# Input projection: moving the low-half weight split of the later steps from the Pool engine to the Vector engine

A Trainium2 kernel in raw Bass, reviewed for correctness before it was run.

## The reference

~~~python
import math
import jax, jax.numpy as jnp
from jax import lax
import numpy as np
D_MODEL = 1024
BATCH = 1
SEQ = 1024
DEPTH = 2
CHUNK = 64
EPS = 1e-6
NEG = -1e30
N_EVEN = (DEPTH + 1) // 2
N_ODD = DEPTH // 2
SSD_HEADS = 16
SSD_HEAD_DIM = 64
SSD_INNER = SSD_HEADS * SSD_HEAD_DIM
SSD_GROUPS = 2
SSD_HPG = SSD_HEADS // SSD_GROUPS
SSD_STATE = 128
SSD_GN = SSD_GROUPS * SSD_STATE
SSD_XBC = SSD_INNER + 2 * SSD_GN
SSD_CONV = 4
ML_HEADS = 4
ML_QK_DIM = 128
ML_V_DIM = 256
ML_QK = ML_HEADS * ML_QK_DIM
ML_INNER = ML_HEADS * ML_V_DIM
ML_CONV = 4
DA_HEADS = 8
DA_QK_DIM = 64
DA_V_DIM = 2 * DA_QK_DIM
DA_QK = DA_HEADS * 2 * DA_QK_DIM
DA_INNER = DA_HEADS * DA_V_DIM
Q_BLOCK = 128
ALIBI_SLOPES = tuple(2.0 ** (-8.0 * (h + 1) / DA_HEADS) for h in range(DA_HEADS))
AB_SIZES = (SSD_INNER, SSD_XBC, SSD_HEADS, ML_INNER, ML_QK, ML_QK, ML_INNER, ML_HEADS, ML_HEADS, ML_INNER)
AB_SPLITS = tuple(int(s) for s in np.cumsum(AB_SIZES)[:-1])
AB_COLS = int(sum(AB_SIZES))
AB_OUT = SSD_INNER + ML_INNER
C_SIZES = (DA_QK, DA_QK, DA_INNER, DA_INNER)
C_SPLITS = tuple(int(s) for s in np.cumsum(C_SIZES)[:-1])
C_COLS = int(sum(C_SIZES))
kernel_name = 'hybrid_ssd_mlstm_diffattn_chunk_causal'
def _f32(a):
    return a.astype(jnp.float32)
def _rms(x):
    return x * lax.rsqrt(jnp.mean(x * x, axis=-1, keepdims=True) + EPS)
def _rmsnorm(x, g):
    xf = _f32(x)
    return (_rms(xf) * _f32(g)).astype(x.dtype)
def _causal_conv(x, w, b):
    k = w.shape[0]
    c = x.shape[-1]
    y = lax.conv_general_dilated(x, w[:, None, :], window_strides=(1,), padding=[(k - 1, 0)],
                                 dimension_numbers=('NWC', 'WIO', 'NWC'), feature_group_count=c)
    return y + b
def _ssd(xbc, dt_raw, z, conv_w, conv_b, dt_bias, a_log, d_skip, norm_g):
    bsz, seqlen, _ = xbc.shape
    nc = seqlen // CHUNK
    xbc = jax.nn.silu(_causal_conv(xbc, conv_w, conv_b))
    xs, bm, cm = jnp.split(xbc, [SSD_INNER, SSD_INNER + SSD_GN], axis=-1)
    xs = xs.reshape(bsz, nc, CHUNK, SSD_GROUPS, SSD_HPG, SSD_HEAD_DIM)
    bm = bm.reshape(bsz, nc, CHUNK, SSD_GROUPS, SSD_STATE)
    cm = cm.reshape(bsz, nc, CHUNK, SSD_GROUPS, SSD_STATE)
    dt = jax.nn.softplus(dt_raw + dt_bias).reshape(bsz, nc, CHUNK, SSD_GROUPS, SSD_HPG)
    a = -jnp.exp(a_log).reshape(SSD_GROUPS, SSD_HPG)
    a_cs = jnp.cumsum(dt * a, axis=2)
    xdt = xs * dt[..., None]
    causal = jnp.tril(jnp.ones((CHUNK, CHUNK), dtype=bool))[None, None, :, :, None, None]
    seg = a_cs[:, :, :, None] - a_cs[:, :, None, :]
    decay = jnp.where(causal, jnp.exp(jnp.where(causal, seg, 0.0)), 0.0)
    cb = jnp.einsum('bclgn,bcsgn->bclsg', cm, bm)
    y_diag = jnp.einsum('bclsg,bclsgr,bcsgrp->bclgrp', cb, decay, xdt)
    def step(state, inp):
        xdt_c, b_c, c_c, acs_c = inp
        y_off = jnp.einsum('blgn,bgrpn->blgrp', c_c, state) * jnp.exp(acs_c)[..., None]
        to_end = jnp.exp(acs_c[:, -1:] - acs_c)
        new_state = state * jnp.exp(acs_c[:, -1])[..., None, None] + \
            jnp.einsum('blgn,blgr,blgrp->bgrpn', b_c, to_end, xdt_c)
        return new_state, y_off
    state0 = jnp.zeros((bsz, SSD_GROUPS, SSD_HPG, SSD_HEAD_DIM, SSD_STATE), jnp.float32)
    mv = lambda t: jnp.moveaxis(t, 1, 0)
    _, y_off = lax.scan(step, state0, (mv(xdt), mv(bm), mv(cm), mv(a_cs)))
    y = y_diag + jnp.moveaxis(y_off, 0, 1) + xs * d_skip.reshape(SSD_GROUPS, SSD_HPG)[:, :, None]
    y = y.reshape(bsz, seqlen, SSD_INNER) * jax.nn.silu(z)
    yg = _rms(y.reshape(bsz, seqlen, SSD_GROUPS, SSD_INNER // SSD_GROUPS))
    return yg.reshape(bsz, seqlen, SSD_INNER) * norm_g
def _mlstm(q, k, v, i_raw, f_raw, o_raw, z, conv_w, conv_b, i_bias, f_bias, norm_g):
    bsz, seqlen, _ = v.shape
    nc = seqlen // CHUNK
    qk = jax.nn.silu(_causal_conv(jnp.concatenate([q, k], axis=-1), conv_w, conv_b))
    q, k = jnp.split(qk, 2, axis=-1)
    q = q.reshape(bsz, nc, CHUNK, ML_HEADS, ML_QK_DIM)
    k = k.reshape(bsz, nc, CHUNK, ML_HEADS, ML_QK_DIM) * (ML_QK_DIM ** -0.5)
    v = v.reshape(bsz, nc, CHUNK, ML_HEADS, ML_V_DIM)
    ig = (i_raw + i_bias).reshape(bsz, nc, CHUNK, ML_HEADS)
    bcum = jnp.cumsum(jax.nn.log_sigmoid(f_raw + f_bias).reshape(bsz, nc, CHUNK, ML_HEADS), axis=2)
    causal = jnp.tril(jnp.ones((CHUNK, CHUNK), dtype=bool))[None, :, :, None]
    def step(carry, inp):
        c_mem, n_mem, m_prev = carry
        q_c, k_c, v_c, ig_c, b_c = inp
        d_log = jnp.where(causal, b_c[:, :, None] - b_c[:, None, :] + ig_c[:, None, :], NEG)
        inter_log = b_c + m_prev[:, None]
        m_t = jnp.maximum(inter_log, jnp.max(d_log, axis=2))
        w_intra = jnp.exp(d_log - m_t[:, :, None])
        w_inter = jnp.exp(inter_log - m_t)
        s = jnp.einsum('bthd,bshd->btsh', q_c, k_c) * w_intra
        num = jnp.einsum('btsh,bshv->bthv', s, v_c) + \
            w_inter[..., None] * jnp.einsum('bthd,bhdv->bthv', q_c, c_mem)
        den = jnp.sum(s, axis=2) + w_inter * jnp.einsum('bthd,bhd->bth', q_c, n_mem)
        h = num / jnp.maximum(jnp.abs(den), jnp.exp(-m_t))[..., None]
        b_end = b_c[:, -1]
        g_log = b_end[:, None] - b_c + ig_c
        m_new = jnp.maximum(b_end + m_prev, jnp.max(g_log, axis=1))
        g = jnp.exp(g_log - m_new[:, None])
        dec = jnp.exp(b_end + m_prev - m_new)
        c_new = dec[..., None, None] * c_mem + jnp.einsum('bsh,bshd,bshv->bhdv', g, k_c, v_c)
        n_new = dec[..., None] * n_mem + jnp.einsum('bsh,bshd->bhd', g, k_c)
        return (c_new, n_new, m_new), h
    carry0 = (jnp.zeros((bsz, ML_HEADS, ML_QK_DIM, ML_V_DIM), jnp.float32),
              jnp.zeros((bsz, ML_HEADS, ML_QK_DIM), jnp.float32),
              jnp.zeros((bsz, ML_HEADS), jnp.float32))
    mv = lambda t: jnp.moveaxis(t, 1, 0)
    _, h = lax.scan(step, carry0, (mv(q), mv(k), mv(v), mv(ig), mv(bcum)))
    h = jnp.moveaxis(h, 0, 1).reshape(bsz, seqlen, ML_HEADS, ML_V_DIM)
    h = h * jax.nn.sigmoid(o_raw).reshape(bsz, seqlen, ML_HEADS, ML_V_DIM)
    h = _rms(h).reshape(bsz, seqlen, ML_INNER) * norm_g
    return h * jax.nn.silu(z)
def _diff_attn(q, k, v, z, lam_q1, lam_k1, lam_q2, lam_k2, subln_g, lambda_init):
    bsz, seqlen, _ = q.shape
    q = q.reshape(bsz, seqlen, DA_HEADS, 2, DA_QK_DIM)
    k = k.reshape(bsz, seqlen, DA_HEADS, 2, DA_QK_DIM)
    v = v.reshape(bsz, seqlen, DA_HEADS, DA_V_DIM)
    lam = jnp.exp(jnp.sum(lam_q1 * lam_k1)) - jnp.exp(jnp.sum(lam_q2 * lam_k2)) + lambda_init
    slopes = jnp.asarray(ALIBI_SLOPES, jnp.float32)
    key_pos = jnp.arange(seqlen)
    key_chunk = key_pos // CHUNK
    nb = seqlen // Q_BLOCK
    qb = jnp.moveaxis(q.reshape(bsz, nb, Q_BLOCK, DA_HEADS, 2, DA_QK_DIM), 1, 0)
    scale = DA_QK_DIM ** -0.5
    def block(args):
        q_blk, blk = args
        q_pos = blk * Q_BLOCK + jnp.arange(Q_BLOCK)
        s = jnp.einsum('bqhjd,bkhjd->bhjqk', q_blk, k) * scale
        dist = jnp.abs(q_pos[:, None] - key_pos[None, :]).astype(jnp.float32)
        allowed = key_chunk[None, :] <= (q_pos // CHUNK)[:, None]
        s = s - (slopes[:, None, None] * dist)[None, :, None]
        p = jax.nn.softmax(jnp.where(allowed, s, -jnp.inf), axis=-1)
        a = p[:, :, 0] - lam * p[:, :, 1]
        return jnp.einsum('bhqk,bkhv->bqhv', a, v)
    o = lax.map(block, (qb, jnp.arange(nb)))
    o = jnp.moveaxis(o, 0, 1).reshape(bsz, seqlen, DA_HEADS, DA_V_DIM)
    o = _rms(o) * subln_g * (1.0 - lambda_init)
    return o.reshape(bsz, seqlen, DA_INNER) * jax.nn.silu(z)
def setup_inputs(seed: int = 0) -> dict:
    key = jax.random.key(seed)
    ks = jax.random.split(key, 24)
    nrm = lambda k, shape, sc: jax.random.normal(k, shape, jnp.float32) * sc
    u = jax.random.uniform(ks[5], (N_EVEN, SSD_HEADS), jnp.float32)
    dt0 = jnp.exp(u * (math.log(0.1) - math.log(0.001)) + math.log(0.001))
    return {
        'x': nrm(ks[0], (BATCH, SEQ, D_MODEL), 1.0),
        'ab_norm_g': 1.0 + nrm(ks[1], (N_EVEN, D_MODEL), 0.02),
        'ab_w_in': nrm(ks[2], (N_EVEN, D_MODEL, AB_COLS), D_MODEL ** -0.5),
        'ab_ssd_conv_w': nrm(ks[3], (N_EVEN, SSD_CONV, SSD_XBC), SSD_CONV ** -0.5),
        'ab_ssd_conv_b': nrm(ks[4], (N_EVEN, SSD_XBC), 0.01),
        'ab_dt_bias': dt0 + jnp.log(-jnp.expm1(-dt0)),
        'ab_a_log': jnp.log(jax.random.uniform(ks[6], (N_EVEN, SSD_HEADS), jnp.float32, 1.0, 16.0)),
        'ab_d_skip': 1.0 + nrm(ks[7], (N_EVEN, SSD_HEADS), 0.1),
        'ab_ssd_norm_g': 1.0 + nrm(ks[8], (N_EVEN, SSD_INNER), 0.02),
        'ab_ml_conv_w': nrm(ks[9], (N_EVEN, ML_CONV, 2 * ML_QK), ML_CONV ** -0.5),
        'ab_ml_conv_b': nrm(ks[10], (N_EVEN, 2 * ML_QK), 0.01),
        'ab_i_bias': nrm(ks[11], (N_EVEN, ML_HEADS), 0.1),
        'ab_f_bias': jnp.linspace(3.0, 6.0, ML_HEADS, dtype=jnp.float32)[None] + nrm(ks[12], (N_EVEN, ML_HEADS), 0.1),
        'ab_ml_norm_g': 1.0 + nrm(ks[13], (N_EVEN, ML_INNER), 0.02),
        'ab_w_out': nrm(ks[14], (N_EVEN, AB_OUT, D_MODEL), AB_OUT ** -0.5),
        'c_norm_g': 1.0 + nrm(ks[15], (N_ODD, D_MODEL), 0.02),
        'c_w_in': nrm(ks[16], (N_ODD, D_MODEL, C_COLS), D_MODEL ** -0.5),
        'c_lam_q1': nrm(ks[17], (N_ODD, DA_QK_DIM), 0.1),
        'c_lam_k1': nrm(ks[18], (N_ODD, DA_QK_DIM), 0.1),
        'c_lam_q2': nrm(ks[19], (N_ODD, DA_QK_DIM), 0.1),
        'c_lam_k2': nrm(ks[20], (N_ODD, DA_QK_DIM), 0.1),
        'c_subln_g': 1.0 + nrm(ks[21], (N_ODD, DA_V_DIM), 0.02),
        'c_w_out': nrm(ks[22], (N_ODD, DA_INNER, D_MODEL), DA_INNER ** -0.5),
        'final_norm_g': 1.0 + nrm(ks[23], (D_MODEL,), 0.02),
    }
def reference(x, ab_norm_g, ab_w_in, ab_ssd_conv_w, ab_ssd_conv_b, ab_dt_bias, ab_a_log, ab_d_skip,
              ab_ssd_norm_g, ab_ml_conv_w, ab_ml_conv_b, ab_i_bias, ab_f_bias, ab_ml_norm_g, ab_w_out,
              c_norm_g, c_w_in, c_lam_q1, c_lam_k1, c_lam_q2, c_lam_k2, c_subln_g, c_w_out,
              final_norm_g):
    for layer in range(DEPTH):
        if layer % 2 == 0:
            i = layer // 2
            h = _f32(_rmsnorm(x, ab_norm_g[i]))
            proj = h @ _f32(ab_w_in[i])
            z_a, xbc, dt_raw, z_b, q, k, v, ig, fg, og = jnp.split(proj, AB_SPLITS, axis=-1)
            y_a = _ssd(xbc, dt_raw, z_a, _f32(ab_ssd_conv_w[i]), _f32(ab_ssd_conv_b[i]), _f32(ab_dt_bias[i]),
                       _f32(ab_a_log[i]), _f32(ab_d_skip[i]), _f32(ab_ssd_norm_g[i]))
            y_b = _mlstm(q, k, v, ig, fg, og, z_b, _f32(ab_ml_conv_w[i]), _f32(ab_ml_conv_b[i]),
                         _f32(ab_i_bias[i]), _f32(ab_f_bias[i]), _f32(ab_ml_norm_g[i]))
            y = jnp.concatenate([y_a, y_b], axis=-1) @ _f32(ab_w_out[i])
        else:
            i = layer // 2
            h = _f32(_rmsnorm(x, c_norm_g[i]))
            proj = h @ _f32(c_w_in[i])
            q, k, v, z = jnp.split(proj, C_SPLITS, axis=-1)
            lambda_init = 0.8 - 0.6 * math.exp(-0.3 * layer)
            y_c = _diff_attn(q, k, v, z, _f32(c_lam_q1[i]), _f32(c_lam_k1[i]), _f32(c_lam_q2[i]),
                             _f32(c_lam_k2[i]), _f32(c_subln_g[i]), lambda_init)
            y = y_c @ _f32(c_w_out[i])
        x = x + y.astype(x.dtype)
    return _rmsnorm(x, final_norm_g)
_drawn_inputs = setup_inputs
def setup_inputs(seed=0):
    import zlib
    import numpy as np
    out = dict(_drawn_inputs(seed))
    spreads = {}
    factors = {'ab_ssd_conv_b': 6.856,
     'ab_ssd_norm_g': 5.0,
     'ab_ml_conv_b': 8.0,
     'ab_i_bias': 8.0,
     'ab_ml_norm_g': 7.642,
     'c_norm_g': 5.3,
     'c_lam_q1': 3.461,
     'c_lam_k1': 7.145,
     'c_lam_q2': 7.974,
     'c_lam_k2': 8.0,
     'c_subln_g': 8.0,
     'final_norm_g': 2.911}
    for name, (base, spread) in spreads.items():
        noise = np.random.default_rng([zlib.crc32(name.encode()), seed]).standard_normal(out[name].shape)
        drawn = base * np.exp(spread * noise) if base else spread * noise
        out[name] = __import__('jax').numpy.asarray(drawn.astype(out[name].dtype))
    for name, factor in factors.items():
        out[name] = (out[name] * factor).astype(out[name].dtype)
    return out
~~~

## The kernel before

This version passed the check below.

Parts that the change does not touch are left out, as marked.

~~~python
from contextlib import ExitStack
import numpy as np
import concourse.bass as bass
from concourse import mybir
F32 = mybir.dt.float32
F32R = mybir.dt.float32r
BF16 = mybir.dt.bfloat16
ALU = mybir.AluOpType
ACT = mybir.ActivationFunctionType
AX = mybir.AxisListType
P = 128
SEQ = 1024
D = 1024
TILES = SEQ // P
KT = D // P
BLK = 512
EPS = 1e-6
MASKED = -1e30
SSD_HEADS, SSD_DIM, SSD_STATE, SSD_GROUPS = 16, 64, 128, 2
SSD_INNER = SSD_HEADS * SSD_DIM
SSD_XBC = SSD_INNER + 2 * SSD_GROUPS * SSD_STATE
ML_HEADS, ML_QK, ML_V = 4, 128, 256
ML_INNER = ML_HEADS * ML_V
CONV = 4
GATES = SSD_HEADS + 2 * ML_HEADS
DECAYS = SSD_HEADS + ML_HEADS
XBC_T = SSD_XBC // P
QK_T = 2 * ML_HEADS * ML_QK // P
FEAT_T = XBC_T + QK_T
AB_OUT_T = (SSD_INNER + ML_INNER) // P
DA_HEADS, DA_QK, DA_V = 8, 64, 128
C_ZA = 0
C_XBC = C_ZA + SSD_INNER
C_DT = C_XBC + SSD_XBC
C_ZB = C_DT + SSD_HEADS
C_Q = C_ZB + ML_INNER
C_K = C_Q + ML_HEADS * ML_QK
C_V = C_K + ML_HEADS * ML_QK
C_IG = C_V + ML_INNER
C_OG = C_IG + 2 * ML_HEADS
# ... lines 41 to 52 left out
class Part:
    def __init__(self, nc, ctx, tag):
        self.nc, self.ctx, self.tag = nc, ctx, tag
    def sb(self, name, shape, dt=F32):
        return self.ctx.enter_context(self.nc.sbuf_tensor(f"{self.tag}_{name}", shape, dt))
    def ps(self, name, shape, dt=F32):
        return self.ctx.enter_context(self.nc.psum_tensor(f"{self.tag}_{name}", shape, dt))
    def sem(self, name):
        return self.nc.alloc_semaphore(f"{self.tag}_{name}")
def mid(ap, n):
    a = ap.unsqueeze(1)
    return a.broadcast_to([a.shape[0], n] + list(a.shape[2:]))
def last(ap, n):
    a = ap.unsqueeze(len(ap.shape))
    return a.broadcast_to(list(a.shape[:-1]) + [n])
def identity(gp, t, sem, done):
    gp.memset(t[:, :], 0.0).then_inc(sem, 1)
# ... lines 70 to 72 left out
PRODUCTS = {"1": ("B11", "11"), "2": ("B21", "12"), "3": ("B22", "s4"), "4": ("T4", "22"), "5": ("T1", "s1"),
            "6": ("T2", "s2"), "7": ("T3", "s3")}
ORDER = "1267543"
FIRST = (("B11", "11"), ("B21", "12"), ("B12", "11"), ("B22", "12"), ("B11", "s1"), ("D21", "22"), ("B12", "s1"), ("T3", "22"))
SLOTS = 3
def projection_ab(nc, x, w_in, rows, feat_cols, feat_out, tok_blocks, tok_out, gate_out):
# ... lines 79 to 81 left out
    HB, HK = BLK // 2, KT // 2
# ... lines 83 to 85 left out
    after = lambda n, kind: n > 0 and kinds[n - 1] == kind
    F0 = len(FIRST)
    seq = lambda n, p: F0 + 7 * (n - 1) + ORDER.index(p) if n else p
    step_at = lambda s: (0, s) if s < F0 else ((s - F0) // 7 + 1, ORDER[(s - F0) % 7])
    split_of = lambda n, p: FIRST[p][0] if n == 0 else PRODUCTS[p][0]
    STEPS = F0 + 7 * (nb - 1)
    GAPS = CONV - 1
    with ExitStack() as ctx:
        ctx.enter_context(nc.cleanup_on_exit())
        m = Part(nc, ctx, "p")
        A = {a: (m.sb(f"hi_{a}", [P, HK, BLK], F32R), m.sb(f"lo_{a}", [P, HK, BLK], F32R))
             for a in ("11", "12", "22", "s1", "s2", "s3", "s4")}
        w_hi = [m.sb(f"w_hi{i}", [P, HK, HB], F32R) for i in range(SLOTS)]
        w_lo = [m.sb(f"w_lo{i}", [P, HK, HB], F32R) for i in range(SLOTS)]
        b11, b12, b21, t2 = (m.sb(n, [P, HK, HB]) for n in ("b11", "b12", "b21", "t2"))
        b22 = [m.sb(f"b22{i}", [P, HK, HB]) for i in (0, 1)]
# ... lines 102 to 117 left out
        XIN = 4
# ... lines 119 to 123 left out
        g_st = [c_acc[0][0:GATES, 0:BLK], h_f[0][0:GATES, 0:4, :].rearrange("p a b -> p (a b)")]
        pair = lambda s: [(bank[2 * j], bank[2 * j + 1]) for j in (s // 2 if s < F0 else (s - F0) % 4,)][0]
        t_bank = [[bank[4], bank[5]], [bank[6], bank[7]]]
        g_bank = [bank[6], bank[5]]
        area = lambda i, k, b: out_raw[:, 2 * k + b, GAPS + i * BLK:GAPS + (i + 1) * BLK]
        operand = lambda n, o: {"B11": b11, "T1": b11, "B12": b12, "T3": b12, "B21": b21, "T2": t2, "T4": t2,
                                "D21": t2, "B22": b22[n % 2]}[o] if (n, o) != (0, "T3") else b21
        b4 = lambda t: t[:, :].rearrange("p (a b) -> p a b", a=4)
        names = """rows_in x_landed0 x_landed1 x_landed2 x_landed3 b11_in b12_in b21_in b22_in0 b22_in1 g_landed ident_ok zeroed
                   rows_T cols_ok squared mean_ok rstd_ok diag_ok x_T d_h d_sum a_hi d_low
                   a_whi l_wlo d_sumw full a_p1 a_first d_out a_out a_tap tapped conv_ok silu_ok c_stored0 c_stored1
                   g_diff g_split g_split_lo g_full g_staged g_stored0 g_stored1
                   t_stored0 t_stored1 t_stored2 t_stored3 t_stored4 t_stored5 t_stored6 t_stored7""".split()
        S = {n: m.sem(n) for n in names}
        filled = lambda n, p, b: 2 * seq(n, p) + b + 1
        outs = lambda n, e, b: 14 * (n - 1) + 2 * e + b + 1
        C11, U2, U3, C22, U4, C21, C12 = range(7)
# ... lines 141 to 144 left out
        def _(sp):
# ... lines 146 to 149 left out
            def load_b(n, j, k):
# ... lines 151 to 153 left out
                if n == 1:
                    if o == "B22":
                        sp.wait_ge(S["x_T"], 2 * TILES)
                    else:
                        sp.wait_ge(S["l_wlo"], {"B11": 4, "B12": 6, "B21": 7}[o] + 1)
                        sp.wait_ge(S["d_sumw"], 2)
                elif n:
                    if o == "B22":
                        sp.wait_ge(S["l_wlo"], (seq(n - 2, "3") if n > 2 else 7) + 1)
                    else:
                        sp.wait_ge(S["l_wlo"], seq(n - 1, {"B11": "5", "B12": "7", "B21": "2"}[o]) + 1)
                    if o == "B21":
                        sp.wait_ge(S["d_sumw"], sum_at(n - 1, "T4"))
                sp.dma_start(operand(n, o)[:, :, :], src).then_inc(S[{"B11": "b11_in", "B12": "b12_in", "B21": "b21_in",
                                                                     "B22": f"b22_in{n % 2}"}[o]], 16)
            def store_feature(n, f):
# ... lines 170 to 221 left out
                if kinds[n] == "t":
                    for i, k in ((1, 1), (1, 0), (0, 1)):
                        store_tokens(n, i, k)
            for s in (0, 1):
                sp.wait_ge(S[f"g_stored{s}"], 16)
                sp.wait_ge(S[f"c_stored{s}"], 16 * 2 * nf)
            for r in range(8):
                sp.wait_ge(S[f"t_stored{r}"], 16 * nt)
        @block.gpsimd
        def _(gp):
            identity(gp, ident, S["ident_ok"], 2)
            gp.memset(half[:, :], -0.5).then_inc(S["zeroed"], 1)
            gp.memset(out_raw[:, :, 0:GAPS], 0.0).then_inc(S["zeroed"], 1)
            gp.wait_ge(S["zeroed"], 1)
            def scale_of(t):
                r = rstd[:, t:t + 1]
                gp.wait_ge(S["squared"], t + 1)
                gp.tensor_scalar(r, sumsq[:, t:t + 1], 1.0 / D, EPS, ALU.mult, ALU.add).then_inc(S["mean_ok"], 1)
                gp.wait_ge(S["mean_ok"], t + 1)
                gp.tensor_tensor(r, r, half[:, :], ALU.pow).then_inc(S["rstd_ok"], 1)
            def diagonal(t):
                gp.wait_ge(S["rstd_ok"], t + 1)
                if t >= 2:
                    gp.wait_ge(S["x_T"], 2 * (t - 1))
                gp.tensor_tensor(diag[t % 2][:, :], ident[:, :], rstd[:, t:t + 1].broadcast_to([P, P]), ALU.mult
                                 ).then_inc(S["diag_ok"], 1)
            def low_weights(s):
                n, p = step_at(s)
                gp.wait_ge(S["a_whi"], s + 1)
                gp.tensor_tensor(w_lo[s % SLOTS][:, :, :], operand(n, split_of(n, p))[:, :, :],
                                 w_hi[s % SLOTS][:, :, :].bitcast(F32), ALU.subtract).then_inc(S["l_wlo"], 1)
            for t in range(4):
                scale_of(t)
                diagonal(t)
            low_weights(0)
            low_weights(1)
            scale_of(4)
            diagonal(4)
            scale_of(5)
            diagonal(5)
            scale_of(6)
            scale_of(7)
            diagonal(6)
            low_weights(2)
            diagonal(7)
            for s in range(3, STEPS):
                low_weights(s)
        @block.scalar
        def _(act):
            def square(t):
                act.wait_ge(S[f"x_landed{t % XIN}"], 16 * (t // XIN + 1))
                if t:
                    act.wait_ge(S["squared"], t)
                nc.scalar.activation(junk[:, :], x_in[t % XIN], ACT.Square, accum_out=sumsq[:, t:t + 1]).then_inc(S["squared"], 1)
            def high_early(t):
                ts = slice(t * P, (t + 1) * P)
                for i, (a, src) in enumerate((("11", raw_11), ("12", raw_12))):
                    act.wait_ge(S["d_h"], 2 * t + i + 1)
                    nc.scalar.copy(A[a][0][:, :, ts], src[:, :, ts]).then_inc(S["a_hi"], 1)
            def high_late(t):
                u = t - 4
                ts = slice(u * P, (u + 1) * P)
                act.wait_ge(S["d_h"], 2 * t + 1)
                nc.scalar.copy(A["22"][0][:, :, ts], h_f[t % 2][:, HK:KT, :]).then_inc(S["a_hi"], 1)
                for i, (a, src) in enumerate((("s1", s1_f[t % 2][:, :, :]), ("s3", h_f[t % 2][:, 0:HK, :]),
                                              ("s2", raw_11[:, :, ts]), ("s4", raw_12[:, :, ts]))):
                    act.wait_ge(S["d_sum"], 4 * u + i + 1)
                    nc.scalar.copy(A[a][0][:, :, ts], src).then_inc(S["a_hi"], 1)
            def high_weights(s):
                n, p = step_at(s)
                o = split_of(n, p)
                if o[0] in "TD":
                    act.wait_ge(S["d_sumw"], sum_at(n, o))
                elif o == "B22":
                    act.wait_ge(S[f"b22_in{n % 2}"], 16 * (n // 2 + 1))
                else:
                    act.wait_ge(S[{"B11": "b11_in", "B12": "b12_in", "B21": "b21_in"}[o]], 16 * (n + 1))
                if s >= SLOTS:
                    act.wait_ge(S["full"], 2 * (s - SLOTS + 1))
                nc.scalar.copy(w_hi[s % SLOTS][:, :, :], operand(n, o)[:, :, :]).then_inc(S["a_whi"], 1)
            def keep_first(n):
                for b in (0, 1):
                    act.wait_ge(S["full"], filled(n, "1", b))
                    if n == 1:
                        act.wait_ge(S["x_T"], 2 * 5)
                        act.wait_ge(S["squared"], 5)
                    else:
                        act.wait_ge(S["d_out"], outs(n - 1, U4, b))
                    nc.scalar.copy(p1[:, b, :], pair(seq(n, "1"))[b][:, :]).then_inc(S["a_p1"], 1)
            def keep_block0(q):
                i, k = divmod(q, 2)
# ... lines 313 to 373 left out
            keep_block0(2)
            for s in range(F0, F0 + SLOTS):
                high_weights(s)
            keep_block0(3)
# ... lines 378 to 380 left out
            for n in range(1, nb):
                for k, p in enumerate(ORDER):
                    s = seq(n, p)
                    if after(n, "t") and k == 0:
                        gate_of_quarter(n - 1, 0, 1, C12)
# ... lines 386 to 394 left out
                    if kinds[n] == "f" and k == 6:
                        first_tap(n, 0)
                        first_tap(n, 1)
                    if s + SLOTS < STEPS:
                        high_weights(s + SLOTS)
            gate_of_quarter(nb - 1, 0, 1, C12)
        @block.vector
        def _(dve):
# ... lines 403 to 416 left out
            def low_early(t):
                ts = slice(t * P, (t + 1) * P)
                for i, (a, src) in enumerate((("11", raw_11), ("12", raw_12))):
                    dve.wait_ge(S["a_hi"], 2 * t + i + 1)
                    dve.tensor_tensor(A[a][1][:, :, ts], src[:, :, ts], A[a][0][:, :, ts].bitcast(F32), ALU.subtract
                                      ).then_inc(S["d_low"], 1)
            def sums_of_tile(t):
# ... lines 424 to 430 left out
                dve.wait_ge(S["d_sum"], 4 * u + 1)
                dve.tensor_tensor(h21, raw_11[:, :, ts], h21, ALU.subtract).then_inc(S["d_sum"], 1)
                dve.wait_ge(S["d_sum"], 4 * u + 2)
                dve.tensor_tensor(raw_11[:, :, ts], s1_f[t % 2][:, :, :], raw_11[:, :, ts], ALU.subtract).then_inc(S["d_sum"], 1)
                dve.wait_ge(S["d_sum"], 4 * u + 3)
                dve.tensor_tensor(raw_12[:, :, ts], raw_12[:, :, ts], raw_11[:, :, ts], ALU.subtract).then_inc(S["d_sum"], 1)
            def low_late(t):
                u = t - 4
                ts = slice(u * P, (u + 1) * P)
                for i, (a, src) in enumerate((("22", h_f[t % 2][:, HK:KT, :]), ("s1", s1_f[t % 2][:, :, :]),
                                              ("s3", h_f[t % 2][:, 0:HK, :]), ("s2", raw_11[:, :, ts]),
                                              ("s4", raw_12[:, :, ts]))):
                    dve.wait_ge(S["a_hi"], 8 + 5 * u + 1 + i)
                    dve.tensor_tensor(A[a][1][:, :, ts], src, A[a][0][:, :, ts].bitcast(F32), ALU.subtract
                                      ).then_inc(S["d_low"], 1)
            def sum_weights(n, o):
# ... lines 447 to 454 left out
                if o == "T1":
                    dve.wait_ge(S["b12_in"], 16 * (n + 1))
                    dve.wait_ge(S["l_wlo"], seq(n, "1") + 1)
                if o == "T2":
                    dve.wait_ge(S[f"b22_in{n % 2}"], 16 * (n // 2 + 1))
                    dve.wait_ge(S["d_sumw"], sum_at(n, "T1"))
                    dve.wait_ge(S["l_wlo"], (seq(n - 1, "4") if n > 1 else 5) + 1)
                if o == "T3" and n:
                    dve.wait_ge(S["d_sumw"], sum_at(n, "T1"))
                if o == "T3" and n == 0:
                    dve.wait_ge(S["b12_in"], 16)
                    dve.wait_ge(S["b22_in0"], 16)
                    dve.wait_ge(S["d_sumw"], 1)
                    dve.wait_ge(S["l_wlo"], 2)
                if o == "T4":
                    dve.wait_ge(S["l_wlo"], seq(n, "6") + 1)
                    dve.wait_ge(S["d_sumw"], sum_at(n, "T2"))
                dve.tensor_tensor(into[:, :, :], x0[:, :, :], x1[:, :, :], ALU.subtract).then_inc(S["d_sumw"], 1)
            def quarters(n, e):
                p = "2675543"[e]
                for b in (0, 1):
                    dve.wait_ge(S["full"], filled(n, p, b))
                    if e in (C11, U2):
                        dve.wait_ge(S["a_p1"], 2 * (n - 1) + b + 1)
                    if e == U2:
                        dve.wait_ge(S["d_out"], outs(n, C11, b))
                    if e in (U3, U4, C22):
                        dve.wait_ge(S["d_out"], outs(n, U3 if e == C22 else U2, b))
                    if e in (C21, C12):
                        dve.wait_ge(S["d_out"], outs(n, C22 if e == C21 else U4, b))
                    if e in (C11, U3, C22, U4):
                        i, k = {C11: (0, 0), U3: (1, 0), C22: (1, 1), U4: (0, 1)}[e]
                        if after(n, "f"):
                            dve.wait_ge(S["conv_ok"], 4 * number[n - 1] + 2 * k + b + 1)
                        else:
                            dve.wait_ge(S[f"t_stored{area_id(i, k, b)}"], 16 * tokens_upto[n])
                    acc = pair(seq(n, p))[b][:, :]
                    src = {C11: p1[:, b, :], U2: p1[:, b, :], U3: p1[:, b, :], U4: p1[:, b, :], C22: area(1, 0, b),
                           C21: area(1, 0, b), C12: area(0, 1, b)}[e]
                    into = {C11: area(0, 0, b), U2: p1[:, b, :], U3: area(1, 0, b), C22: area(1, 1, b), U4: area(0, 1, b),
                            C21: area(1, 0, b), C12: area(0, 1, b)}[e]
                    if e == C21:
                        dve.tensor_tensor(into, src, acc, ALU.subtract).then_inc(S["d_out"], 1)
                    else:
                        dve.tensor_tensor(into, acc, src, ALU.add).then_inc(S["d_out"], 1)
            def conv(n, f):
                i = 4 * number[n] + f
                acc = c_acc[f % 2][:, :]
                raw = lambda j: out_raw[:, f, j:j + SEQ]
                dve.wait_ge(S["a_tap"], i + 1)
                for j in range(1, CONV):
                    if j > 1:
                        dve.wait_ge(S["tapped"], (CONV - 2) * i + j - 1)
                    c = i + KT + j * FEAT_T
                    dve.scalar_tensor_tensor(out=acc, in0=raw(j), scalar=cols[:, c:c + 1], in1=acc, op0=ALU.mult, op1=ALU.add
                                             ).then_inc(S["tapped" if j < CONV - 1 else "conv_ok"], 1)
            dve.wait_ge(S["rows_T"], 1)
            dve.tensor_copy(cols[:, :], bank[3][:, 0:nrows]).then_inc(S["cols_ok"], 1)
            dve.wait_ge(S["cols_ok"], 1)
            gained(0)
            for t in range(1, 4):
                gained(t)
                low_early(t - 1)
            low_early(3)
            sum_weights(0, "D21")
            gained(4)
            sums_of_tile(4)
            low_late(4)
            gained(5)
            sums_of_tile(5)
            low_late(5)
            dve.wait_ge(S["g_landed"], 32)
            dve.tensor_tensor(g_raw[:, KT:, :], g_raw[:, HK:KT, :], g_raw[:, 0:HK, :], ALU.subtract).then_inc(S["g_diff"], 1)
            dve.wait_ge(S["g_diff"], 1)
            dve.tensor_copy(g_hi[:, :, :], g_raw[:, :, :]).then_inc(S["g_split"], 1)
            dve.wait_ge(S["g_split"], 1)
            dve.tensor_tensor(g_lo[:, :, :], g_raw[:, :, :], g_hi[:, :, :].bitcast(F32), ALU.subtract).then_inc(S["g_split_lo"], 1)
            gained(6)
            sums_of_tile(6)
            low_late(6)
            gained(7)
            sums_of_tile(7)
            low_late(7)
            sum_weights(0, "T3")
            sum_weights(1, "T1")
            sum_weights(1, "T2")
            sum_weights(1, "T3")
            for n in range(1, nb):
                turned = (lambda f: conv(n - 1, f)) if after(n, "f") else (lambda f: None)
                turned(0)
                turned(1)
                quarters(n, C11)
                turned(2)
                quarters(n, U2)
                sum_weights(n, "T4")
                turned(3)
                quarters(n, U3)
                if n + 1 < nb:
                    sum_weights(n + 1, "T1")
                    sum_weights(n + 1, "T2")
                quarters(n, C22)
                quarters(n, U4)
                quarters(n, C21)
                if n + 1 < nb:
                    sum_weights(n + 1, "T3")
                quarters(n, C12)
        @block.tensor
        def _(pe):
            def transpose_tile(t):
                pe.wait_ge(S["diag_ok"], t + 1)
                if t == 1:
                    pe.wait_ge(S["cols_ok"], 1)
                if t >= 2:
                    pe.wait_ge(S["d_h"], (t - 1) * 2)
                for s in (0, 1):
                    for k in range(HK):
                        mm = pe.matmul(t_bank[t % 2][s][:, k * P:(k + 1) * P],
                                       x_in[t % XIN][:, (HK * s + k) * P:(HK * s + k + 1) * P], diag[t % 2][:, :],
                                       start=True, stop=True)
                    mm.then_inc(S["x_T"], 1)
            def product(n, p):
                s = seq(n, p)
                wh, wl = w_hi[s % SLOTS], w_lo[s % SLOTS]
                ah, al = A[FIRST[p][1] if n == 0 else PRODUCTS[p][1]]
                opens, closes = n > 0 or p % 2 == 0, n > 0 or p % 2 == 1
                pe.wait_ge(S["l_wlo"], s + 1)
                if n == 0:
                    pe.wait_ge(S["d_low"], 7 if p == 0 else 8 if p < 4 else 25)
                    if p == 6:
                        pe.wait_ge(S["g_staged"], 1)
                if n == 1 and p == "6":
                    pe.wait_ge(S["g_staged"], 2)
                if n == 1 and p in "673":
                    pe.wait_ge(S["d_low"], {"7": 26, "6": 27, "3": 28}[p])
                for b in (0, 1):
                    if F0 <= s < F0 + 4:
                        pe.wait_ge(S["a_first"], 2 * (s - F0) + b + 1)
                    if s >= F0 + 4:
                        n4, p4 = step_at(s - 4)
                        if p4 == "1":
                            pe.wait_ge(S["a_p1"], 2 * (n4 - 1) + b + 1)
                        else:
                            last_read = {"2": C11, "6": U2, "7": U3, "5": U4, "4": C21, "3": C12}[p4]
                            pe.wait_ge(S["d_out"], outs(n4, last_read, b))
                    out = pair(s)[b]
                    if kinds[n] == "f":
                        fs = slice(b * P, (b + 1) * P)
                        for k in range(HK):
                            for i, (x0, x1) in enumerate(((wh, ah), (wh, al), (wl, ah))):
# ... lines 604 to 632 left out
            for t in range(1, 4):
                transpose_tile(t)
            for p in range(F0):
                product(0, p)
                if p == 3:
# ... lines 638 to 642 left out
T_DT, T_DA, T_EACS, T_NACS, T_U, T_EMT = 0, 16, 32, 48, 64, 68
T_ALL = 72
# ... lines 645 to 651 left out
OUT_QT = 4
# ... lines 653 to 656 left out
def scan_gates(nc, keep, gate_rows, dt_bias, a_log, i_bias, f_bias, feat, tok, chunk, load_consts):
    with ExitStack() as ctx:
# ... lines 659 to 701 left out
        MAXIMA_DONE = 27 + 2 * TILES
# ... lines 703 to 779 left out
        def _(dve):
# ... lines 781 to 818 left out
            chain(dve.tensor_tensor(table[:, :, T_U:T_U + ML_HEADS], raw[:, :, SSD_HEADS:SSD_HEADS + ML_HEADS],
                                    s[:, :, f], ALU.subtract))
            chain(dve.tensor_copy(table[:, :, T_DT:T_DT + SSD_HEADS], sp_[:, :, 0:SSD_HEADS]))
            chain(dve.tensor_copy(table[:, :, T_DA:T_DA + SSD_HEADS], x[:, :, 0:SSD_HEADS]))
# ... lines 823 to 837 left out
def scan_chunks(nc, keep, yT, feat, tok, chunk, w_out, w_ahead):
    VW = ML_V + 1
    HG = SSD_HEADS // SSD_GROUPS
    XS, BT, CT, QT, KTL = 0, 8, 10, 12, 16
    with ExitStack() as ctx:
# ... lines 843 to 880 left out
        S = {n: m.sem(n) for n in names}
# ... lines 882 to 884 left out
        TURNS = ((2, 3), (0, 1))
# ... lines 886 to 1216 left out
def out_projection(nc, tag, yT, x, w_out, w_ahead, x1):
    HALF = D // 2
    QT, Q = OUT_QT, AB_OUT_T // OUT_QT
    PIECES = 2 * Q
    with ExitStack() as ctx:
# ... lines 1222 to 1225 left out
        w_raw, w_landed = w_ahead["raw"], w_ahead["landed"]
        w_hi = [m.sb(f"w_hi{i}", [P, QT, HALF], F32R) for i in (0, 1)]
        w_lo = [m.sb(f"w_lo{i}", [P, QT, HALF], F32R) for i in (0, 1)]
        xr = m.sb("xr", [P, TILES, HALF])
        ps = m.ps("ps", [P, 8, 512])
        S = {n: m.sem(n) for n in "a_yhi a_whi d_ylo d_wlo p_part d_x1 x_landed x1_stored".split()}
# ... lines 1232 to 1257 left out
        def _(act):
            for i in range(PIECES):
                if i >= 2:
                    act.wait_ge(S["p_part"], TILES * (i - 1))
                for c in (2 * i, 2 * i + 1):
                    nc.scalar.copy(half(y_hi[i % 2], c), whole(c)).then_inc(S["a_yhi"], 1)
                    if c % 2 == 0:
                        act.wait_ge(w_landed[i % 2], 16 * (i // 2 + 1))
                        nc.scalar.copy(w_hi[i % 2][:, :, :], w_raw[i % 2][:, :, :]).then_inc(S["a_whi"], 1)
        @block.vector
        def _(dve):
# ... lines 1269 to 1273 left out
            for i in range(PIECES):
                if i == Q + 1:
                    residual(0)
                for c in (2 * i, 2 * i + 1):
                    dve.wait_ge(S["a_yhi"], c + 1)
                    dve.tensor_tensor(half(y_lo[i % 2], c), whole(c), half(y_hi[i % 2], c).bitcast(F32),
                                      ALU.subtract).then_inc(S["d_ylo"], 1)
                    if c % 2 == 0:
                        dve.wait_ge(S["a_whi"], i + 1)
                        dve.tensor_tensor(w_lo[i % 2][:, :, :], w_raw[i % 2][:, :, :], w_hi[i % 2][:, :, :].bitcast(F32),
                                          ALU.subtract).then_inc(S["d_wlo"], 1)
            residual(1)
        @block.tensor
        def _(pe):
            for i in range(PIECES):
                j, q = divmod(i, Q)
                pe.wait_ge(S["d_wlo"], i + 1)
                wl, wh = w_lo[i % 2], w_hi[i % 2]
                for t in range(TILES):
                    if t % 4 == 0:
# ... lines 1294 to 1302 left out
UNITS_RING = 6
W_RAW = 2
def layer2(nc, x1, norm_g, w_in, lams, subln_g, w_out, final_g, yt_dram, z_dram, out):
    LAMBDA_INIT = 0.8 - 0.6 * float(np.exp(-0.3))
    SCALE = DA_QK ** -0.5
    H = DA_HEADS
    SLOPES = [2.0 ** (-8.0 * (h + 1) / H) for h in range(H)]
    N = TILES * H
    F = DA_QK
# ... lines 1312 to 1315 left out
    U_PROJ = len(units)
# ... lines 1317 to 1321 left out
    def both(*pairs):
        return [(kind, h, s) for kind, h in pairs for s in (0, 1)]
    groups += both(("q", 1), ("k", 1), ("z", 0), ("q", 2), ("k", 2), ("z", 1), ("q", 3), ("k", 3), ("z", 2), ("q", 4),
                   ("k", 4), ("z", 3))
    groups += [("v", 1, o) for o in range(8)]
    groups += both(("q", 5), ("k", 5), ("q", 6), ("k", 6), ("z", 4), ("q", 7), ("k", 7), ("z", 5), ("z", 6), ("z", 7))
    G = len(groups)
    group_of = {g: i for i, g in enumerate(groups)}
    qk_upto = [sum(kind in "qk" for kind, _, _ in groups[:i + 1]) for i in range(G)]
    def units_in(g):
        kind, a, _ = groups[g]
        return [unit_of[("v", 4 * a + f)] for f in range(4)] if kind == "v" else [unit_of[(kind, a)]]
    last_use = {u: max(g for g in range(G) if u in units_in(g)) for u in range(U_PROJ)}
    PRE = 2
# ... lines 1336 to 1357 left out
    BATCH = 4
    OUT_ORDER = (0, 1, 2, 3, 6, 7, 5, 4)
    at_upto = [sum(n % TILES // 4 + 1 for n in range(m)) for m in range(N + 1)]
    with ExitStack() as ctx:
# ... lines 1362 to 1365 left out
        w_raw = [m.sb(f"w_raw{i}", [P, SEQ]) for i in range(W_RAW)]
        w_hi = m.sb("w_hi", [P, UNITS_RING, D], F32R)
        w_lo = m.sb("w_lo", [P, UNITS_RING, D], F32R)
        q_hi = [m.sb(f"q_hi{i}", [P, SEQ], F32R) for i in (0, 1)]
        q_lo = [m.sb(f"q_lo{i}", [P, SEQ], F32R) for i in (0, 1)]
# ... lines 1371 to 1397 left out
        XIN = 4
# ... lines 1399 to 1411 left out
        EARLY = TILES // 2
        BEHIND = {0: (4, 5), 1: (6, 7)}
        names = """rows_in x_landed0 x_landed1 x_landed2 x_landed3 w_landed0 w_landed1 const_in pool_ok iota_ok dist_ok
                   rows_T cols_ok squared mean_ok rstd_ok diag_ok normed x_T hf_ok hhi_ok h_ok
                   w_high l_wlo full a_fe d_fe lam_sum lam_exp lam_ok
                   p_s p_at p_o p_yT d_t d_rc d_coef d_a d_o d_mean d_yT a_p a_at a_ss l_rstd l_yn y_stored0 y_stored1 z_stored
                   yz_landed0 yz_landed1 yz_landed2 yz_landed3 d_yg a_yghi d_yglo p_unit p_c res_in fin_in d_x2 a_fss d_fmean l_frstd fin_ok d_res
                   out_stored""".split()
        S = {n: m.sem(n) for n in names}
# ... lines 1421 to 1427 left out
        def _(sp):
# ... lines 1429 to 1432 left out
            def load_unit(u):
                kind, i = units[u]
                if u >= W_RAW:
                    sp.wait_ge(S["l_wlo"], u - W_RAW + 1)
                if kind == "o":
                    j, q = divmod(i, 4)
# ... lines 1439 to 1509 left out
            for t in (2, 3, 5, 6):
                sp.dma_start(x2[t], x1[t * P:(t + 1) * P, :]).then_inc(S["res_in"], 16)
            sp.wait_ge(S["l_wlo"], len(units) - 1)
            sp.dma_start(x2[7], x1[7 * P:8 * P, :]).then_inc(S["res_in"], 16)
            for i, t in enumerate(OUT_ORDER):
# ... lines 1515 to 1518 left out
        def _(gp):
            def low_unit(u):
                w = u % UNITS_RING
                gp.wait_ge(S["w_high"], u + 1)
                gp.tensor_tensor(w_lo[:, w, :], w_raw[u % W_RAW][:, :], w_hi[:, w, :].bitcast(F32),
                                 ALU.subtract).then_inc(S["l_wlo"], 1)
            gp.memset(ident[:, :], 0.0).then_inc(S["pool_ok"], 1)
            gp.memset(half[:, :], -0.5).then_inc(S["pool_ok"], 1)
# ... lines 1527 to 1576 left out
        def _(act):
# ... lines 1578 to 1592 left out
            def high_unit(u, after=None):
                act.wait_ge(S[f"w_landed{u % W_RAW}"], 16 * (u // W_RAW + 1))
                if u >= UNITS_RING:
                    if u - UNITS_RING < U_PROJ:
                        act.wait_ge(S["full"], last_use[u - UNITS_RING] + 1)
                    else:
                        act.wait_ge(S["p_unit"], u - UNITS_RING - U_PROJ + 1)
                nc.scalar.copy(w_hi[:, u % UNITS_RING, :], w_raw[u % W_RAW][:, :]).then_inc(S["w_high"], 1)
            def keep(g):
                kind, a, s = groups[g]
# ... lines 1603 to 1620 left out
            def softmax(n):
                W = (n % TILES + 1) * P
# ... lines 1623 to 1693 left out
        def _(dve):
# ... lines 1695 to 1701 left out
            def low(t):
                ts = slice(t * P, (t + 1) * P)
                for s in (0, 1):
                    dve.wait_ge(S["hhi_ok"], t * 2 + (s + 1))
                    dve.tensor_tensor(h_lo[:, 4 * s:4 * s + 4, ts], h_f[t % 2][s],
                                      h_hi[:, 4 * s:4 * s + 4, ts].bitcast(F32), ALU.subtract).then_inc(S["h_ok"], 1)
            def keep_low(g):
                kind, a, s = groups[g]
                if kind not in "qk":
                    return
                dve.wait_ge(S["a_fe"], g + 1)
                c = slice(s * BLK, (s + 1) * BLK)
                if kind == "q":
                    e = dve.scalar_tensor_tensor(out=q_lo[a % 2][:, c], in0=ps[:, bank_of(g), :], scalar=SCALE / SLOPES[a],
                                                 in1=q_hi[a % 2][:, c].bitcast(F32), op0=ALU.mult, op1=ALU.subtract)
                else:
                    e = dve.tensor_tensor(k_lo[a % 2][:, c], ps[:, bank_of(g), :], k_hi[a % 2][:, c].bitcast(F32),
                                          ALU.subtract)
                e.then_inc(S["d_fe"], 1)
            def high_unit(u):
                dve.wait_ge(S[f"w_landed{u % W_RAW}"], 16 * (u // W_RAW + 1))
                if u >= UNITS_RING:
                    dve.wait_ge(S["full"], last_use[u - UNITS_RING] + 1)
                dve.tensor_copy(w_hi[:, u % UNITS_RING, :], w_raw[u % W_RAW][:, :]).then_inc(S["w_high"], 1)
            def maxima(n):
                h, t = divmod(n, TILES)
                W = (t + 1) * P
# ... lines 1729 to 1735 left out
            def combine(n):
                W = (n % TILES + 1) * P
# ... lines 1738 to 1767 left out
            def gate_low(h):
                dve.wait_ge(S["a_yghi"], h + 1)
                dve.tensor_tensor(h_lo[:, h, :], yg[h % 2], h_hi[:, h, :].bitcast(F32), ALU.subtract).then_inc(S["d_yglo"], 1)
            dve.wait_ge(S["rows_T"], 1)
            dve.tensor_copy(cols[:, :], ps[:, 5, 0:KT]).then_inc(S["cols_ok"], 1)
# ... lines 1773 to 1791 left out
            dve.wait_ge(S["lam_exp"], 1)
            dve.tensor_tensor(neg_lam[:, :], lam2[:, 1:2], lam2[:, 0:1], ALU.subtract).then_inc(S["lam_ok"], 1)
            dve.wait_ge(S["lam_ok"], 1)
            dve.tensor_scalar(neg_lam[:, :], neg_lam[:, :], -LAMBDA_INIT, None, ALU.add).then_inc(S["lam_ok"], 1)
# ... lines 1796 to 1853 left out
        def _(pe):
# ... lines 1855 to 1867 left out
            def step(i):
# ... lines 1869 to 1871 left out
                if k == 0:
                    pe.wait_ge(S["l_wlo"], max(units_in(g)) + 1)
                    if g == 0:
                        pe.wait_ge(S["h_ok"], TILES)
# ... lines 1876 to 1882 left out
                if kind == "v":
                    u = units_in(g)[0] % UNITS_RING
                    ts, ks = slice(b * P, (b + 1) * P), slice(k * P, (k + 1) * P)
                    pairs = ((h_hi[:, k, ts], w_hi[:, u:u + 4, ks]), (h_hi[:, k, ts], w_lo[:, u:u + 4, ks]),
                             (h_lo[:, k, ts], w_hi[:, u:u + 4, ks]))
                    o = o.rearrange("p (f c) -> p f c", c=P)
                else:
                    u, ts = units_in(g)[0], slice(b * BLK, (b + 1) * BLK)
                    wh, wl = proj_w(w_hi, u)[:, k, :], proj_w(w_lo, u)[:, k, :]
                    pairs = ((wh, h_hi[:, k, ts]), (wh, h_lo[:, k, ts]), (wl, h_hi[:, k, ts]))
                for q, (x, y) in enumerate(pairs):
# ... lines 1894 to 1896 left out
            def scores(n):
                h, t = divmod(n, TILES)
                W = (t + 1) * P
# ... lines 1900 to 1979 left out
            for k in range(KT - 1):
                pe.wait_ge(S["d_yglo"], k + 1)
                pe.wait_ge(S["l_wlo"], U_PROJ + k // 2 + 1)
                for t in OUT_ORDER[:6]:
                    out_step(0, t, k)
# ... lines 1985 to 1994 left out
            for t in OUT_ORDER:
                out_step(0, t, KT - 1).then_inc(S["p_c"], 1)
            pe.wait_ge(S["l_wlo"], len(units))
            for i, t in enumerate(OUT_ORDER):
                pe.wait_ge(S["d_x2"], i + 1)
# ... lines 2000 to 2002 left out
def hybrid(nc, x, ab_norm_g, ab_w_in, ab_ssd_conv_w, ab_ssd_conv_b, ab_dt_bias, ab_a_log, ab_d_skip, ab_ssd_norm_g,
           ab_ml_conv_w, ab_ml_conv_b, ab_i_bias, ab_f_bias, ab_ml_norm_g, ab_w_out, c_norm_g, c_w_in, c_lam_q1,
           c_lam_k1, c_lam_q2, c_lam_k2, c_subln_g, c_w_out, final_norm_g, out):
    def scratch(name, shape):
        return nc.dram_tensor(name, shape, F32, kind="Internal").ap()
# ... lines 2008 to 2050 left out
_INS = ['x', 'ab_norm_g', 'ab_w_in', 'ab_ssd_conv_w', 'ab_ssd_conv_b', 'ab_dt_bias', 'ab_a_log', 'ab_d_skip',
# ... lines 2052 to 2054 left out
def kernel(**inputs):
# ... lines 2056 to 2059 left out
    for name in _INS:
        a = np.ascontiguousarray(inputs[name])
        arrays[f"in_{name}"] = a
        args.append(nc.dram_tensor(f"in_{name}", a.shape, mybir.dt.from_np(a.dtype), kind="ExternalInput").ap())
    args.append(nc.dram_tensor("out_0", (1, SEQ, D), F32, kind="ExternalOutput").ap())
# ... lines 2065 to 2068 left out
~~~

## The change

Each weight block of the first projection is split into a rounded high half and a residual low half. The residual subtraction `w_lo = operand - w_hi` ran on gpsimd for every step. The change leaves only the first `F0 + 2` steps there and gives the rest to the faster Vector engine, spread between its conv taps and output quarters so that each residual is ready about two steps ahead of the matmuls. The same semaphore `l_wlo` keeps counting finished residuals in step order.

~~~diff
--- before.py
+++ after.py
@@ -263,9 +263,9 @@
             scale_of(7)
             diagonal(6)
             low_weights(2)
             diagonal(7)
-            for s in range(3, STEPS):
+            for s in range(3, F0 + 2):
                 low_weights(s)
         @block.scalar
         def _(act):
             def square(t):
@@ -507,8 +507,15 @@
                         dve.wait_ge(S["tapped"], (CONV - 2) * i + j - 1)
                     c = i + KT + j * FEAT_T
                     dve.scalar_tensor_tensor(out=acc, in0=raw(j), scalar=cols[:, c:c + 1], in1=acc, op0=ALU.mult, op1=ALU.add
                                              ).then_inc(S["tapped" if j < CONV - 1 else "conv_ok"], 1)
+            def low_weights(s):
+                if s >= STEPS:
+                    return
+                n, p = step_at(s)
+                dve.wait_ge(S["a_whi"], s + 1)
+                dve.tensor_tensor(w_lo[s % SLOTS][:, :, :], operand(n, split_of(n, p))[:, :, :],
+                                  w_hi[s % SLOTS][:, :, :].bitcast(F32), ALU.subtract).then_inc(S["l_wlo"], 1)
             dve.wait_ge(S["rows_T"], 1)
             dve.tensor_copy(cols[:, :], bank[3][:, 0:nrows]).then_inc(S["cols_ok"], 1)
             dve.wait_ge(S["cols_ok"], 1)
             gained(0)
@@ -540,22 +547,29 @@
             sum_weights(1, "T2")
             sum_weights(1, "T3")
             for n in range(1, nb):
                 turned = (lambda f: conv(n - 1, f)) if after(n, "f") else (lambda f: None)
+                low_weights(seq(n, "1") + 2)
                 turned(0)
                 turned(1)
+                low_weights(seq(n, "2") + 2)
                 quarters(n, C11)
                 turned(2)
+                low_weights(seq(n, "6") + 2)
                 quarters(n, U2)
                 sum_weights(n, "T4")
                 turned(3)
+                low_weights(seq(n, "7") + 2)
                 quarters(n, U3)
                 if n + 1 < nb:
                     sum_weights(n + 1, "T1")
                     sum_weights(n + 1, "T2")
+                low_weights(seq(n, "5") + 2)
                 quarters(n, C22)
                 quarters(n, U4)
+                low_weights(seq(n, "4") + 2)
                 quarters(n, C21)
+                low_weights(seq(n, "3") + 2)
                 if n + 1 < nb:
                     sum_weights(n + 1, "T3")
                 quarters(n, C12)
         @block.tensor
~~~

## The check

The check is the build for the chip, then a run in the instruction-level simulator with its race detector on. The run must end, and the outputs must be finite and agree with the reference within bounds. The ways it can end:

A. it passes
B. a data race: two accesses to the same memory (SBUF, PSUM or DRAM) that nothing orders, a PSUM bank conflict among them
C. a semaphore race: a wait that different increments can meet, or an increment or clear that is not ordered with a wait and can change what the wait sees
D. deadlock or hang: instructions wait on each other for ever, whether the build finds the cycle, the simulator stops, or the run times out
E. NaN or inf turns up in an output or on the way
F. wrong values: finite, but they differ from the reference by more than the check allows
G. a read of memory that was never written or still holds another tile's data, or an access out of bounds
H. the build refuses the kernel: no space, an operand or instruction that the hardware rules do not allow, or a check of the builder such as low-precision accumulation
I. the chip stops the program with an error

## The review, before the run

**Numbers.** `F0 = len(FIRST) = 8`, and block n ≥ 1 holds steps 8+7(n-1) to 14+7(n-1). There are 20 feature tiles (5 blocks) and 8 token blocks, so `nb` should be 13 and `n + 1 < nb` holds for most trips.

**Coverage of steps.** gpsimd now does s = 0..9. Per trip the Vector engine does steps +2, +3, +4, +5, +6, +7, +8, in rising order. Each step up to `STEPS - 1` is done once, and the `s >= STEPS` guard drops the tail. The total count of `l_wlo` is right.

**Self-waits on `l_wlo`.** The Vector engine is now producer and consumer of this semaphore, so every wait it makes that needs its own increment must come after that increment.
- T4: `dve.wait_ge(S["l_wlo"], seq(n, "6") + 1)` needs step +2, done at the top of the trip. Safe.
- T2 of n+1: `seq(n - 1, "4") + 1` needs step +5 of the current trip, issued just before `quarters(n, U3)`. Safe.
- T1 of n+1: `dve.wait_ge(S["l_wlo"], seq(n, "1") + 1)` runs with n+1. In trip n = 1 that is `seq(2, "1") + 1 = 16`, so residuals 0..15 must be finished. T1 overwrites `b11`, which residual 15 reads as B11, so the wait itself is needed.

At that point gpsimd has given 10 increments (s = 0..9). The Vector engine has given 4 (s = 10, 11, 12, 13). The count is 14.

Residual 14 is `low_weights(seq(n, "5") + 2)`, just after `sum_weights(n + 1, "T2")`. Residual 15 is `low_weights(seq(n, "4") + 2)`, after U4. Both stand later in the same in-order stream, so the Vector engine waits for itself.

Before the change gpsimd ran independently and supplied residuals 14 and 15 while the Vector engine waited here. No shown code on another engine increments `l_wlo` now. PE then stops at product 14 (`l_wlo >= 15`), and `high_weights(17)` on ACT waits for that product.

**Handover between two incrementers.** The wait in T1 of block 1 (`l_wlo >= 9`) proves residual 8 finished before the Vector engine starts. Nothing shown proves residual 9 finished before the Vector engine's increment for residual 10. That one waits `a_whi >= 11`, whose copy waits `full >= 16`, meaning product 7 only.

PE's wait for product 9, `l_wlo >= 10`, could therefore be met by nine gpsimd increments plus one Vector increment. By timing gpsimd should finish first, but a strict semaphore check could object before the stall is reached. This is the main rival outcome.

**`w_lo` slots.** Residual s reuses the slot of s-3. `a_whi >= s + 1` follows `full >= 2 * (s - SLOTS + 1)`, so the matmuls of s-3 are over. Safe.

**Operand reads.** Save for the B21 load of block 2, which waits for the handover count of 10, the `l_wlo` waits of the B11, B21 and B22 loads and of the T sums still cover their readers. The in-place T3 and T4 sums follow the Vector engine's own reads.

**Other waits by the moved code.** `low_weights(B+2)`, with B the first step of block n, needs ACT past the previous `first_tap(n, 0/1)`, which needs C21, already done. `B+3`, `B+4` and `B+5` need products B, B+1 and B+2. The residuals and PSUM readers those products need come earlier in the stream. No further cycle is visible, though some ACT lines are not shown.

**Shapes, dtypes, numerics.** The instruction is the same fp32 subtraction with the same `bitcast(F32)` view. All operands are SBUF, span 128 partitions and start in one quadrant. A build refusal, NaN or wrong values from this are unlikely.

**Least trusted place:** `sum_weights(n + 1, "T1")` after `quarters(n, U3)`, ahead of the residual it waits for.

Chances: A 2, B 2, C 28, D 65, E 0, F 1, G 1, H 1, I 0.

Forecast: D

## The result

The version failed with a semaphore race.

~~~text
SemaphoreRace: PE (I-2718) waits for semaphore $125 p_l_wlo >= 10, which can be met by Pool (I-458) (incremented it to 10) and also by DVE (I-1279) (incremented it to 11): on hardware the wait may pass after either.
~~~

## The repair

A later version passed the same check. Against the failing version:

~~~diff
--- before.py
+++ after.py
@@ -507,18 +507,20 @@
                         dve.wait_ge(S["tapped"], (CONV - 2) * i + j - 1)
                     c = i + KT + j * FEAT_T
                     dve.scalar_tensor_tensor(out=acc, in0=raw(j), scalar=cols[:, c:c + 1], in1=acc, op0=ALU.mult, op1=ALU.add
                                              ).then_inc(S["tapped" if j < CONV - 1 else "conv_ok"], 1)
             def low_weights(s):
                 if s >= STEPS:
                     return
                 n, p = step_at(s)
                 dve.wait_ge(S["a_whi"], s + 1)
+                if s == F0 + 2:
+                    dve.wait_ge(S["l_wlo"], F0 + 2)
                 dve.tensor_tensor(w_lo[s % SLOTS][:, :, :], operand(n, split_of(n, p))[:, :, :],
                                   w_hi[s % SLOTS][:, :, :].bitcast(F32), ALU.subtract).then_inc(S["l_wlo"], 1)
             dve.wait_ge(S["rows_T"], 1)
             dve.tensor_copy(cols[:, :], bank[3][:, 0:nrows]).then_inc(S["cols_ok"], 1)
             dve.wait_ge(S["cols_ok"], 1)
             gained(0)
             for t in range(1, 4):
                 gained(t)
                 low_early(t - 1)
@@ -554,28 +556,27 @@
                 low_weights(seq(n, "2") + 2)
                 quarters(n, C11)
                 turned(2)
                 low_weights(seq(n, "6") + 2)
                 quarters(n, U2)
                 sum_weights(n, "T4")
                 turned(3)
                 low_weights(seq(n, "7") + 2)
                 quarters(n, U3)
-                if n + 1 < nb:
-                    sum_weights(n + 1, "T1")
-                    sum_weights(n + 1, "T2")
                 low_weights(seq(n, "5") + 2)
                 quarters(n, C22)
                 quarters(n, U4)
                 low_weights(seq(n, "4") + 2)
                 quarters(n, C21)
                 low_weights(seq(n, "3") + 2)
                 if n + 1 < nb:
+                    sum_weights(n + 1, "T1")
+                    sum_weights(n + 1, "T2")
                     sum_weights(n + 1, "T3")
                 quarters(n, C12)
         @block.tensor
         def _(pe):
             def transpose_tile(t):
                 pe.wait_ge(S["diag_ok"], t + 1)
                 if t == 1:
                     pe.wait_ge(S["cols_ok"], 1)
                 if t >= 2:
~~~

## Which parts matter

Each of these was run through the same check:

- only the part of the repair at lines 516 to 516 (from `dve.tensor_tensor(w_lo[s % SLOTS][:, :, :], operand(n, split_of(n, p))`) of the failing version: deadlocked ("DeadlockException: Deadlock detected! / simulate(): machine quiescent with 8 timeline(s) still parked — deadlock: /   core 0 I-118: parked on SemWait { wait: SyncWait { sync_type: semaphore, id: 131, ant_name: Some("p_a_out"), wait_mode: sem_ge_imm, wait_value: Some(3), wait_reg: None }, receive_overhead_ns: 0 }")
- only the part of the repair at lines 563 to 565 (from `if n + 1 < nb:`) of the failing version: failed with a semaphore race, as before
- only the part of the repair at lines 573 to 573 (from `sum_weights(n + 1, "T3")`) of the failing version: failed with a semaphore race, as before
- the repair without its part at lines 516 to 516 (from `dve.tensor_tensor(w_lo[s % SLOTS][:, :, :], operand(n, split_of(n, p))`) of the failing version: failed with a semaphore race, as before
- the repair without its part at lines 563 to 565 (from `if n + 1 < nb:`) of the failing version: deadlocked ("DeadlockException: Deadlock detected! / simulate(): machine quiescent with 8 timeline(s) still parked — deadlock: /   core 0 I-118: parked on SemWait { wait: SyncWait { sync_type: semaphore, id: 131, ant_name: Some("p_a_out"), wait_mode: sem_ge_imm, wait_value: Some(3), wait_reg: None }, receive_overhead_ns: 0 }")
- the repair without its part at lines 573 to 573 (from `sum_weights(n + 1, "T3")`) of the failing version: deadlocked ("DeadlockException: Deadlock detected! / simulate(): machine quiescent with 6 timeline(s) still parked — deadlock: /   core 0 I-126: parked on SemWait { wait: SyncWait { sync_type: semaphore, id: 131, ant_name: Some("p_a_out"), wait_mode: sem_ge_imm, wait_value: Some(7), wait_reg: None }, receive_overhead_ns: 0 }")

## Why

**The race.** `F0 = len(FIRST)` is 8. After the change gpsimd runs `for s in range(3, F0 + 2)`, so it makes one increment of `l_wlo` for each of steps 0 to 9, ten in all. The Vector engine's first increment is `low_weights(seq(n, "1") + 2)` in trip n = 1, which is step 8 + 0 + 2 = 10.

PE waits `pe.wait_ge(S["l_wlo"], s + 1)`. A wait for 10 is therefore step 9, product "2" of block 1. In the message, Pool's I-458 brought the semaphore to 10, so it is residual 9. DVE's I-1279 brought it to 11, so it is residual 10.

Nothing orders these two increments:
- Residual 9 on gpsimd waits only for `a_whi >= 10`.
- Residual 10 on the Vector engine waits for `a_whi >= 11`. The ACT copy behind that waits for `full >= 2 * (10 - 3 + 1) = 16`, the end of product 7, which needs `l_wlo >= 8`.
- Earlier in the Vector stream, T1 of block 1 waits `l_wlo >= seq(1, "1") + 1 = 9`. That proves residual 8 finished, not residual 9.

Nine Pool increments plus one Vector increment also make 10. PE may then start product 9 while `w_lo[9 % 3]`, slot 0, still holds residual 6 or a half-written residual 9. `l_wlo` is read as "residuals 0 to s are done", and that reading holds only while the increments come in step order.

**What removes it.** The repair adds `if s == F0 + 2:` and `dve.wait_ge(S["l_wlo"], F0 + 2)`. Before its first own increment, the Vector engine waits until all ten Pool increments are in. Only Pool has incremented up to then, so that wait is itself unambiguous, and every later increment comes from the Vector engine in order. This creates the missing order, so it is a cure and not a silencing.

The runs agree. The repair without this part fails with a semaphore race, as before; this part alone gets past the race.

**A second fault behind it.** With the wait alone, the run deadlocks. In code order of trip n = 1, `sum_weights(n + 1, "T1")` stands after `quarters(n, U3)` and before `low_weights(seq(n, "5") + 2)`. T1 waits `seq(2, "1") + 1 = 16`. By then the Vector engine has done steps 10 to 13, so the count is 14. Residuals 14 and 15 are `low_weights(seq(n, "5") + 2)` and `low_weights(seq(n, "4") + 2)`, both later in the same in-order stream. The Vector engine waits for itself.

The repair moves T1 and T2 below `low_weights(seq(n, "3") + 2)`, where the count is 17. Its two other parts, the removal at 563 to 565 and the insertion at 573, do only this, and neither affects the race. Without the removal the deadlock stays, parked at `p_a_out` 3. Without the insertion the T1 and T2 sums of blocks n ≥ 2 are never made, and the run parks later, at `p_a_out` 7.

**Not settled.** The printed deadlock text names only a waiter on `p_a_out`, not the Vector engine, so the self-wait rests on the code. By the code, the sync engine's load of B21 for n = 2 also waits for `l_wlo >= 10`; the message does not mention it.

## On a chip

It can do harm: if the Vector engine's residual 10 finishes before Pool's residual 9, PE multiplies by stale or half-written low weights, and nothing reports that those sums are slightly wrong. This rests on the code and on the Trainium skill's "Trainium Architecture — The Big Picture", which says the engines run in parallel and are ordered only by semaphores; how often the order turns on a chip is not shown. By the code's arithmetic the program would in any case hang later in T1 of block 2 (on a chip, not run), so the wrong sums could reach the final output only once that fault is mended.

## The review in hindsight

The review named the cause exactly: the handover between two incrementers, the PE wait `l_wlo >= 10`, and "nine gpsimd increments plus one Vector increment". It chose D at 65 against C at 28.

The step that went wrong is the weighing. The sentence "By timing gpsimd should finish first, but a strict semaphore check could object before the stall is reached." proved right in both halves, yet the review kept this as "the main rival outcome". It had already found no wait that enforces the order, the check states that the race detector is on, and its list defines a semaphore race as "a wait that different increments can meet". The tool's message reports exactly such a wait, although in the run the expected order did occur.

Placing both faults on the count of `l_wlo` shows which one the run reaches first; the review had that order right and doubted only whether the check would object. The ambiguous value is 10, with the Vector engine's first increment to 11. The self-wait stalls at 14, after three more Vector increments.

The deadlock it forecast is real: the run with only the handover wait added deadlocks, and the move of T1 and T2 is needed. It was the second fault, not the first.

## What to carry to other kernels

When the work behind a counting semaphore moves from one engine to another partway through a sequence, the new engine's first increment must be ordered after the old one's last, for example by a wait for the old one's full count; otherwise a wait near the handover can be met by the wrong increment. A likely order in time does not close that gap. When an engine becomes the producer of a semaphore it also waits on, compare each such wait with the increments that engine has already issued above it and those that other engines can still supply. If both kinds of fault are found on one semaphore, both need mending; placing them by its count shows which one the run reaches first.
